# A change to a kernel

A Trainium2 kernel in raw Bass. Each change is traced through the code before it is run; then its result is given, and at the end why.

## The inputs

From the reference program:

~~~python
D_MODEL = 1024
BATCH = 1
SEQ = 256
DEPTH = 2
HEAD_DIM = 64
NA_HEADS = 8
GQA_Q_HEADS = 8
GQA_KV_HEADS = 2
GRID_W = 64
NA_WIN_ROWS = 8
NA_WIN_COLS = 16
SWA_WINDOW = 128
SWA_BLOCK = 128
ROPE_THETA = 10000.0
PEER_HEADS = 8
PEER_N_KEYS = 128
PEER_N_EXPERTS = PEER_N_KEYS * PEER_N_KEYS
PEER_TOPK = 16
PEER_KEY_DIM = 256
PEER_CHUNK = 128
N_BRANCH = 2
EPS = 1e-6
NA_WIDTH = NA_HEADS * HEAD_DIM
GQA_Q_WIDTH = GQA_Q_HEADS * HEAD_DIM
GQA_KV_WIDTH = GQA_KV_HEADS * HEAD_DIM
IN_SPLITS = (NA_WIDTH, 2 * NA_WIDTH, 3 * NA_WIDTH,
             3 * NA_WIDTH + GQA_Q_WIDTH,
             3 * NA_WIDTH + GQA_Q_WIDTH + GQA_KV_WIDTH,
             3 * NA_WIDTH + GQA_Q_WIDTH + 2 * GQA_KV_WIDTH)
IN_COLS = IN_SPLITS[-1] + N_BRANCH * D_MODEL
CTX_LEN = 256
D_MIX = D_MODEL
W_ATTN = D_MIX // 4
W_FOURIER = D_MIX // 4
W_CONV = D_MIX // 4
W_POOL = D_MIX // 4
N_Q_HEADS = W_ATTN // HEAD_DIM
N_KV_HEADS = 2
Q_PER_KV = N_Q_HEADS // N_KV_HEADS
N_FOURIER_HEADS = 4
def setup_inputs(seed=0):
    out = dict(first_inputs(seed))
    for name, value in second_inputs(seed + 1).items():
        if name != "x":
            out[name + "_2"] = value
    return out
def setup_inputs(seed=0):
    import zlib
    import numpy as np
    out = dict(_drawn_inputs(seed))
    spreads = {}
    factors = {'norm_mix': 6.101,
     'gate_bias': 8.0,
     'qk_norm': 7.759,
     'na_rpb': 3.153,
     'swa_sink': 8.0,
     'norm_ffn': 5.435,
     'g_norm1_2': 5.109,
     'g_norm2_2': 10.591,
     'q_norm_g_2': 8.0,
     'k_norm_g_2': 8.0,
     'conv_dw_b_2': 55.588,
     'conv_ln_g_2': 64.0,
     'conv_ln_b_2': 64.0,
     'pool_scale_2': 7.326}
    for name, (base, spread) in spreads.items():
        noise = np.random.default_rng([zlib.crc32(name.encode()), seed]).standard_normal(out[name].shape)
        drawn = base * np.exp(spread * noise) if base else spread * noise
        out[name] = __import__('jax').numpy.asarray(drawn.astype(out[name].dtype))
    for name, factor in factors.items():
        out[name] = (out[name] * factor).astype(out[name].dtype)
    return out
~~~

## The kernel

This version passes the check below. Parts that the changes do not touch are left out, as marked.

~~~python
import math
from contextlib import ExitStack
import numpy as np
import concourse.bass as bass
from concourse import mybir
FP32 = mybir.dt.float32
U32 = mybir.dt.uint32
ALU = mybir.AluOpType
ACT = mybir.ActivationFunctionType
AX = mybir.AxisListType
P = 128
D = 1024
KD = D // P
T = 256
TT = T // P
DEPTH = 2
EPS = 1e-6
HD = 64
NA_HEADS = 8
GQA_HEADS = 8
GRID_W = 64
GRID_H = T // GRID_W
WIN_ROWS, WIN_COLS = 8, 16
SWA_WINDOW = 128
THETA = 10000.0
KEYS = 128
TOPK = 16
PEER_HEADS = 8
HALVES = 2 * PEER_HEADS
CONV = 31
CONV_PAD = CONV // 2
POOL_WINDOWS = (2, 4, 8, 16)
D_FF = 2816
KF = D_FF // P
N_MOD = 6 * KD
SCALE = HD ** -0.5
MASKED = -1e30
BT = 16
RING = 4
N_QK1, N_V1, N_GATE = 13, 5, 2 * KD
N_FM2, N_TM2 = 9, 3
WIDE = 4
TM_WIDE = WIDE
MOD_PAD = P // WIDE
MOD_ROUNDS = N_MOD // (WIDE * WIDE)
MOD_STEPS = MOD_ROUNDS * KD
MOD_NORM, MOD_HEADS, MOD_MERGE, MOD_FFN = 4, 4, 4, 4
MOD_UNITS = range(0, N_GATE, 2)
GQA_ORDER = [h for pair in zip(range(4), range(4, 8)) for h in pair]
ATT2_ORDER = [0, 2, 1, 3]
def columns(parts):
    at, out = 0, {}
    for name, n in parts:
        out[name] = (at, n)
        at += n
    return out, at
C1, C1_N = columns([
    ("ones_d", P), ("head_mean", P), ("rot1", P), ("ident", P), ("iota16", TOPK),
    ("cos1", 2 * T), ("sin1", 2 * T), ("swa_mask", 2 * T), ("na_mask", 2 * T), ("eps", 1), ("cond", 2 * KD)]
    + [(f"{n}{l}", w) for l in range(DEPTH) for n, w in (
        ("b_mod", N_MOD), ("g_mix", KD), ("g_ffn", KD), ("g_qk", 4), ("gate_bias", N_GATE), ("sink", GQA_HEADS),
        ("sub_keys", 2 * KEYS))])
C2, C2_N = columns([
    ("ones_c", P), ("rot2", P), ("cos2", 2 * T), ("sin2", 2 * T), ("dft_d", 2 * P), ("dft_n", 2 * TT * T),
    ("pool", len(POOL_WINDOWS) * TT * T)]
    + [(f"{n}{l}", w) for l in range(DEPTH) for n, w in (
        ("g1", KD), ("g2", KD), ("g_q", 1), ("g_k", 1), ("dw_w", 2 * CONV), ("dw_b", 2),
        ("ln_g", 2), ("ln_b", 2), ("pool_scale", 2))])
TILES_MIX1 = N_MOD * KD + (N_QK1 + N_V1 + N_GATE) * KD + 2 * KD * 4 + KD * KD + HALVES * KD
TILES_L2 = (N_FM2 + TM_WIDE) * KD + 4 + 4 + 2 + KD * KD + 2 * KF * KD + KD * KF
def blocks(tiles):
    return -(-tiles // BT)
BLOCKS_L1 = blocks(TILES_MIX1)
N_BLOCKS = -(-DEPTH * (BLOCKS_L1 + blocks(TILES_L2)) // RING) * RING
SLOTS = PEER_HEADS * TOPK
PICKS = TT * SLOTS
HEADS = TT * PEER_HEADS
ROWS = 8
GROUP = 2
GROUPS = PICKS // GROUP
TILE_GROUPS = SLOTS // GROUP
Y_AT = 4
def item_table():
    at, table = 0, {}
    def add(name, n=1):
        nonlocal at
        table.setdefault(name, []).extend(range(at, at + n))
        at += n
    def attention(name, units, beside=None):
        for u in range(min(2, units)):
            add(name + "S")
        for u in range(units):
            add(name + "T")
            if u + 2 < units:
                add(name + "S")
            if beside:
                add(beside)
            add(name + "O")
    for l in range(DEPTH):
        for name, n in (("norm", 1), ("qk", 7), ("headnorm", 7), ("val", 3), ("rot", 3)):
            add(f"{name}{l}", n)
        attention(f"att{l}", N_GATE, f"gate{l}")
        add(f"branch{l}", 8)
        for name, n in (("out", 4), ("fnorm", 1), ("query", 8), ("score", 8), ("ytr", 2 * TT)):
            add(f"{name}{l}", n)
    for l in range(DEPTH):
        for name, n in (("norm2_", 1), ("fm", 9),
                        ("tm", 2 * TT), ("hn2_", 3), ("rot2_", 2)):
# ... lines 109 to 112 left out
        streams = 2 if l == 0 else 1
        for name, n in (("dft", 3 * streams), ("four", 2), ("pool", 2 * streams), ("plin", 2),
                        ("mean", 1), ("var", 1), ("pw", 2), ("out2_", 8), ("fnorm2_", 1),
                        ("ffn", 2 * KF), ("ffo", 8)):
            add(f"{name}{l}", n)
    return table
ITEMS = item_table()
def attention_order(units):
    steps = [("S", u) for u in range(min(2, units))]
    for u in range(units):
        steps.append(("T", u))
        if u + 2 < units:
            steps.append(("S", u + 2))
        steps.append(("G", u))
        steps.append(("O", u))
    return steps
def program(nc, stream, consts1, consts2, x_in, ctx_in, na_bias, experts, out):
    ctx = ExitStack()
    with ctx:
        def sb(name, shape, dt=FP32):
            return ctx.enter_context(nc.sbuf_tensor(name, shape, dt))
# ... lines 134 to 142 left out
        arena = sb("arena", [P, KEYS * T])
        work = [ctx.enter_context(nc.psum_tensor(f"work{b}", [P, 512], FP32)) for b in range(4)]
        sc_t = sb("sc_t", [P, KD, MOD_PAD])
        mod_row = sb("mod_row", [P, 2, 512])
        mods = sb("mods", [P, DEPTH, N_MOD, 2])
        acc = ctx.enter_context(nc.psum_tensor("acc", [P, 2 * D], FP32))
        y_acc = acc[:, 0:D]
        tok = acc[:, D:2 * D]
        used = [0]
        def carve(*shape):
            n = math.prod(shape)
            view = arena[:, used[0]:used[0] + n]
            used[0] += n
            assert used[0] <= KEYS * T, used[0]
            if len(shape) == 2:
                return view.rearrange("p (a b) -> p a b", b=shape[1])
            if len(shape) == 3:
                return view.rearrange("p (a b c) -> p a b c", b=shape[1], c=shape[2])
            return view
        raw1 = carve(14, T)
        sq1 = carve(7, 2 * T)
        rs1 = carve(7, 2 * T)
        qk1 = carve(14, T)
        rtmp = carve(2 * T)
        v1 = carve(TT, N_V1 * P)
        gates = carve(N_GATE, T)
        bias1 = carve(NA_HEADS, 2 * T)
        prob = carve(3, 2 * T)
        prob_t = carve(2, 2 * T)
        o1 = carve(8, T)
        merged = carve(KD, T)
        mtmp = carve(2, 2 * T)
        rnorm = carve(2 * T)
        used[0] = 0
        rows = carve(ROWS, 2 * D)
        qp = carve(HALVES, T)
        sc = carve(TT, HALVES, KEYS)
        sc_rest = carve(KEYS)
        sv = carve(2, TOPK)
        si_f = carve(2, TOPK)
        si = carve(2, TOPK).bitcast(U32)
        cand = carve(TOPK, TOPK)
        cand_rest = carve(TOPK * TOPK)
        top = carve(TOPK)
        sel = carve(TOPK).bitcast(U32)
        place_i = carve(2, TOPK).bitcast(U32)
        place_f = carve(2 * TOPK)
        eq = carve(2 * TOPK, TOPK)
        key = carve(2 * TOPK)
        expert_f = carve(TOPK)
        expert = carve(PICKS).bitcast(U32)
        expd = carve(PICKS)
        ssum = carve(HEADS)
        gate = carve(PICKS)
        dot = carve(PICKS)
        gel = carve(PICKS)
        product = carve(2, D)
        diag = carve(ROWS, P)
        y_row = carve(D)
        rnorm_f = carve(T)
# ... lines 203 to 225 left out
        used[0] = mark
        hid = carve(KF, 2 * T)
        used[0] = max(used_mix, used[0])
        mixed = x1[:, :, :].rearrange("p k t -> p (k t)")
        mix_lo = mixed.rearrange("p (k t) -> p k t", t=2 * T)
        mix_hi = h1[:, :, :].rearrange("p k t -> p (k t)").rearrange("p (k t) -> p k t", t=2 * T)
        csq = small[:, 0:4 * T].rearrange("p (a b) -> p a b", b=2 * T)
        ab = small[:, 0:4 * T].rearrange("p (a b) -> p a b", b=2 * T)
        zp = small[:, 4 * T:8 * T].rearrange("p (a b) -> p a b", b=2 * T)
        yf = y_tok[:, 0, :].rearrange("p (a b) -> p a b", b=2 * T)
        cs = y_tok[:, 1, :].rearrange("p (a b) -> p a b", b=2 * T)
        def k1(name, l=""):
            at, n = C1[f"{name}{l}"]
            return c1[:, at:at + n]
        def k2(name, l=""):
            at, n = C2[f"{name}{l}"]
            return c2[:, at:at + n]
        sems = {}
        def sem(name):
            if name not in sems:
                sems[name] = ctx.enter_context(nc.semaphore(name))
            return sems[name]
        block_full = [sem(f"block_full{s}") for s in range(RING)]
        block_free = [sem(f"block_free{s}") for s in range(RING)]
        rows_full = [sem(f"rows_full{s}") for s in range(ROWS)]
        rows_free = [sem(f"rows_free{s}") for s in range(ROWS)]
        bank_full = sem("bank_full")
        bank_free = [sem(f"bank_free{b}") for b in range(4)]
        def copied(eng, name, j):
            m = ITEMS[name][j]
            eng.wait_ge(bank_free[m % 4], m // 4 + 1)
        class Steps:
            def __init__(self, eng, name):
                self.eng, self.own, self.n = eng, f"{name}_step", {}
            def step(self, ins, name=None, last=True):
                name = name or self.own
                self.n[name] = self.n.get(name, 0) + 1
                ins.then_inc(sem(name), 1)
                if last:
                    self.eng.wait_ge(sem(name), self.n[name])
            def need(self, name, n):
                self.eng.wait_ge(sem(name), n)
            def full(self, name, j=0):
                m = ITEMS[name][j]
                self.eng.wait_ge(bank_full, m + 1)
                return work[m % 4]
            def free(self, ins, name, j=0):
                m = ITEMS[name][j]
                ins.then_inc(bank_free[m % 4], 1)
                self.eng.wait_ge(bank_free[m % 4], m // 4 + 1)
        block = ctx.enter_context(nc.Block())
# ... lines 277 to 307 left out
        def mix2(n):
            return mix_lo[:, n, :] if n < 4 else mix_hi[:, n - 4, :]
        @block.sync
        def _(sp):
            sp.dma_start(x1[:, :, :], x_in.rearrange("k p t -> p k t")).then_inc(sem("x_loaded"), 16)
            for s in range(RING):
                sp.dma_start(ring[:, s, :, :].rearrange("p a b -> p (a b)"), stream[s, :, :])\
                  .then_inc(block_full[s], 16)
            with sp.Fori(1, N_BLOCKS // RING) as i:
                for s in range(RING):
                    sp.wait_ge(block_free[s], i)
                    sp.dma_start(ring[:, s, :, :].rearrange("p a b -> p (a b)"),
                                 stream[bass.ds(i * RING + s, 1), :, :].rearrange("a p n -> p (a n)"))\
                      .then_inc(block_full[s], 16)
            copied(sp, f"ffo{DEPTH - 1}", KD - 1)
            sp.dma_start(out.rearrange("k p t -> p k t"), x2[:, :, T:2 * T]).then_inc(sem("stored"), 16)
            sp.wait_ge(sem("stored"), 16)
        @block.gpsimd
        def _(pool):
            pool.memset(sc_t[:, :, :], 0.0).then_inc(sem("sc_zero"), 1)
            pool.dma_start(c1[:, :], consts1[:, :]).then_inc(sem("c1_loaded"), 16)
            for l in range(DEPTH):
                if l:
                    copied(pool, f"ytr{l - 1}", 2 * TT - 1)
                pool.dma_start(bias1[:, :, :].rearrange("p a b -> p (a b)"), na_bias[l, :, :])\
                    .then_inc(sem("bias_loaded"), 16)
                for n in range(PICKS):
                    if n % TOPK == 0:
                        pool.wait_ge(sem(f"picked{l}"), n // TOPK + 1)
                    m = l * PICKS + n
                    if m >= ROWS:
                        pool.wait_ge(rows_free[m % ROWS], m // ROWS)
                    pool.indirect_dma_start(rows[:, m % ROWS, :], None, experts[l],
                                            bass.IndirectOffsetOnAxis(ap=expert[:, n:n + 1], axis=0))\
                        .then_inc(rows_full[m % ROWS], 16)
            copied(pool, f"ytr{DEPTH - 1}", 2 * TT - 1)
            pool.dma_start(c2[:, :], consts2[:, :]).then_inc(sem("c2_loaded"), 16)
            pool.dma_start(x2[:, :, 0:T], ctx_in.rearrange("k p t -> p k t")).then_inc(sem("ctx_loaded"), 16)
            pool.memset(glu[:, :, :, :], 0.0).then_inc(sem("glu_zero"), 1)
        @block.tensor
        def _(pe):
            at = [0]
            owed = []
            def mm(o, w, r, start=True, stop=True, inc=None, **kw):
                ins = nc.tensor.matmul(o, w, r, start=start, stop=stop, **kw)
                if inc is not None:
                    ins.then_inc(inc, 1)
                elif owed:
                    ins.then_inc(owed.pop(0), 1)
                return ins
            def tile():
                b, j = divmod(at[0], BT)
                if j == 0:
                    pe.wait_ge(block_full[b % RING], 16 * (b // RING + 1))
                at[0] += 1
                return ring[:, b % RING, j, :]
            def read(n=1):
                for end in range(at[0] - n + 1, at[0] + 1):
                    if end % BT == 0:
                        owed.append(block_free[(end // BT - 1) % RING])
            def tiles(n):
                b, j = divmod(at[0], BT)
                assert j + n <= BT
                if j == 0:
                    pe.wait_ge(block_full[b % RING], 16 * (b // RING + 1))
                at[0] += n
                return ring[:, b % RING, j:j + n, :].rearrange("p a b -> p (a b)")
            def align():
                n = -at[0] % BT
                at[0] += n
                read(n)
            def bank(name, j=0):
                m = ITEMS[name][j]
                if m >= 4:
                    pe.wait_ge(bank_free[m % 4], m // 4)
                return work[m % 4]
            def group(o, n_k, rhs, last, first=None):
                for k in range(n_k):
                    w = tile()
                    if first:
                        pe.wait_ge(sem(first[0]), first[1] * (k + 1))
                    read_inc = last and k == n_k - 1
                    mm(o, w, rhs(k), k == 0, k == n_k - 1, inc=bank_full if read_inc else None)
                    read()
            def pairs(name, n_tiles, n_k, rhs, first=None):
                for j in range(-(-n_tiles // 2)):
                    b = bank(name, j)
                    m = min(2, n_tiles - 2 * j)
                    for a in range(m):
                        for k in range(n_k):
                            if first and j == 0 and a == 0:
                                pe.wait_ge(sem(first), k + 1)
                            mm(b[:, a * T:(a + 1) * T], tile(), rhs(k), k == 0, k == n_k - 1,
                               inc=bank_full if (a == m - 1 and k == n_k - 1) else None)
                            read()
            def square_sum(name, ready, ones, src, n_k, cols):
                b = bank(name)
                pe.wait_ge(sem(ready), 1)
                for k in range(n_k):
                    mm(b[:, 0:cols], ones, src(k), k == 0, k == n_k - 1,
                       inc=bank_full if k == n_k - 1 else None)
            def transpose_to(o, src, ident, inc=None):
                ins = nc.tensor.transpose(o, src, ident)
                if inc is not None:
                    ins.then_inc(inc, 1)
            def attention(name, units, prob_, prob_t_, ready, beside=None, more=None):
                pe.wait_ge(sem(ready[0]), ready[1])
# ... lines 415 to 445 left out
            for l in range(DEPTH):
                mod_at = [0]
                def mod_steps(n):
                    for _ in range(n):
                        r, k = divmod(mod_at[0], KD)
                        mod_at[0] += 1
                        if r + k == 0:
                            pe.wait_ge(sem("cond_silu"), 1)
                        for c in range(WIDE):
                            mm(acc[c * MOD_PAD:(c + 1) * MOD_PAD, r * 512:(r + 1) * 512], sc_t[:, k, :], tiles(WIDE),
                               k == 0, k == KD - 1,
                               inc=sem(f"mod_full{l}") if (k == KD - 1 and c == WIDE - 1) else None,
                               skip_group_check=True)
                            read(WIDE)
                def mod_turn(r):
                    pe.wait_ge(sem(f"mod_row{l}"), r + 1)
                    if r:
                        pe.wait_ge(sem(f"mod_set{l}"), r)
                    for i in range(WIDE):
                        o = (MOD_ROUNDS * WIDE + i) * P
                        transpose_to(acc[:, o:o + P], mod_row[:, r % 2, i * P:(i + 1) * P], k1("ident"),
                                     sem(f"mod_turned{l}") if i == WIDE - 1 else None)
                square_sum(f"norm{l}", f"sq_mix{l}", k1("ones_d"), lambda k: h1[:, k, :], KD, T)
                mod_steps(MOD_NORM)
                pairs(f"qk{l}", N_QK1, KD, lambda k: h1[:, k, :], first=f"h_mix{l}")
                for j in range(7):
                    w = 2 * T if j < 6 else T
                    b = bank(f"headnorm{l}", j)
                    pe.wait_ge(sem(f"sq_head{l}"), j + 1)
                    mm(b[:, 0:w], k1("head_mean"), sq1[:, j, 0:w], inc=bank_full)
                wide = [bank(f"val{l}", t) for t in range(TT)]
                for k in range(KD):
                    w = tiles(WIDE)
                    for t in range(TT):
                        mm(wide[t][:, :], h1[:, k, t * P:(t + 1) * P], w, k == 0, k == KD - 1,
                           inc=bank_full if k == KD - 1 else None)
                    read(WIDE)
                b = bank(f"val{l}", TT)
                ws = [tile() for _ in range(KD)]
                for t in range(TT):
                    for k in range(KD):
                        mm(b[:, t * P:(t + 1) * P], h1[:, k, t * P:(t + 1) * P], ws[k], k == 0, k == KD - 1,
                           inc=bank_full if (t == TT - 1 and k == KD - 1) else None)
                read(KD)
                mod_steps(MOD_HEADS)
                for j in range(3):
# ... lines 492 to 494 left out
                    src = qk1[:, 8 + 2 * j:10 + 2 * j, :].rearrange("p a b -> p (a b)")
                    mm(b[:, 0:w], k1("rot1"), src[:, 0:w], inc=bank_full)
                attention(f"att{l}", units1(l), prob, prob_t, (f"rotated{l}", 3, f"val{l}", TT),
                          f"gate{l}", mod_steps)
# ... lines 499 to 515 left out
                for j in range(8):
# ... lines 517 to 519 left out
                    for a in range(4):
                        hp = 4 * quad + a
                        mm(b[:, a * KEYS:(a + 1) * KEYS], qp[:, hp, t * P:(t + 1) * P],
                           sk[:, (hp % 2) * KEYS:(hp % 2 + 1) * KEYS], inc=bank_full if a == 3 else None)
                def add_up(t):
                    for a in range(2):
                        b = bank(f"ytr{l}", 2 * t + a)
                        pe.wait_ge(sem(f"y_row{l}"), 2 * t + a + 1)
                        for i in range(4):
                            transpose_to(b[:, i * P:(i + 1) * P], y_row[:, (4 * a + i) * P:(4 * a + i + 1) * P],
                                         k1("ident"), bank_full if i == 3 else None)
                for t in range(TT):
                    if t:
                        pe.wait_ge(sem(f"dotted{l}"), t * TILE_GROUPS)
                    else:
                        pe.wait_ge(sem(f"mod_set{l}"), MOD_ROUNDS)
                    for k in range(KD):
                        transpose_to(tok[:, k * P:(k + 1) * P], h1[:, k, t * P:(t + 1) * P], k1("ident"),
                                     sem(f"tok{l}") if k == KD - 1 else None)
                    if t:
                        pe.wait_ge(sem(f"y_row{l}"), 2 * t)
                    for j in range(SLOTS):
                        if t and j == Y_AT:
                            add_up(t - 1)
                        n = t * SLOTS + j
                        s = (l * PICKS + n) % ROWS
                        pe.wait_ge(sem(f"weighed{l}"), n + 1)
                        for a in range(2):
                            mm(y_acc[:, a * 512:(a + 1) * 512], diag[:, s, :], rows[:, s, D + a * 512:D + (a + 1) * 512],
                               j == 0, j == SLOTS - 1, inc=rows_free[s] if a else None)
                add_up(TT - 1)
            pe.wait_ge(sem("c2_loaded"), 16)
            for l in range(DEPTH):
                lo = 0 if l == 0 else T
                n_c = 2 * T - lo
                square_sum(f"norm2_{l}", f"sq2_{l}", k1("ones_d"), lambda k: h2[:, k, :], KD, 2 * T)
                for n in range(N_FM2):
                    c = 0 if n == 2 else lo
                    b = bank(f"fm{l}", n)
                    group(b[:, c:2 * T], KD, lambda k: h2[:, k, c:2 * T], True,
                          (f"h2_{l}", 2) if n == 0 else None)
                ws = [tiles(TM_WIDE) for _ in range(KD)]
                for t in range(2 * TT):
                    n = (N_TM2 if t >= lo // P else 1) * P
                    b = bank(f"tm{l}", t)
                    for k in range(KD):
                        mm(b[:, 0:n], h2[:, k, t * P:(t + 1) * P], ws[k][:, 0:n], k == 0, k == KD - 1,
                           inc=bank_full if k == KD - 1 else None)
                read(KD * TM_WIDE)
                for j in range(3):
                    c = 0 if j == 2 else lo
                    b = bank(f"hn2_{l}", j)
                    pe.wait_ge(sem(f"sq_head2_{l}"), j + 1)
                    mm(b[:, c:2 * T], k1("head_mean"), sq2[:, j, c:2 * T], inc=bank_full)
                for j in range(2):
                    b = bank(f"rot2_{l}", j)
                    pe.wait_ge(sem(f"qk_normed2_{l}"), 2 + j)
                    for a in range(2 - j):
                        mm(b[:, a * T:(a + 1) * T], k2("rot2"), raw2[:, 2 * j + a, T:2 * T],
                           inc=bank_full if a == 1 - j else None)
                if l == 0:
# ... lines 581 to 585 left out
                for s in range(lo // T, 2):
                    i0 = 3 * (s - lo // T)
                    for t in range(TT):
                        b = bank(f"dft{l}", i0 + t)
                        for a in range(2):
                            mm(b[:, a * T:(a + 1) * T], f2[:, a, s * T + t * P:s * T + (t + 1) * P],
                               k2("dft_d"), inc=bank_full if a == 1 else None)
                    b = bank(f"dft{l}", i0 + 2)
                    copied(pe, f"dft{l}", i0 + 1)
                    for a in range(2):
                        for t in range(TT):
                            for part in range(2):
                                c = (2 * t + part) * T
                                mm(b[:, a * T:(a + 1) * T],
                                   ab[:, t, (2 * a + part) * P:(2 * a + part + 1) * P], dn[:, c:c + T],
                                   t + part == 0, t + part == 2,
# ... lines 602 to 606 left out
                copied(pe, f"tm{l}", 2 * TT - 1)
                pm = k2("pool")
                for s in range(lo // T, 2):
                    for c in range(2):
                        b = bank(f"pool{l}", 2 * (s - lo // T) + c)
                        for a in range(2):
                            for t in range(TT):
                                o = ((2 * c + a) * TT + t) * T
                                mm(b[:, a * T:(a + 1) * T], p2[:, s * TT + t, c * P:(c + 1) * P],
                                   pm[:, o:o + T], t == 0, t == TT - 1,
                                   inc=bank_full if a + t == 2 else None)
                for c in range(2):
                    b = bank(f"plin{l}", c)
                    copied(pe, f"pool{l}", 2 * (n_c // T) - 1)
                    group(b[:, lo:2 * T], 1, lambda k: zp[:, c, lo:2 * T], True)
                b = bank(f"mean{l}")
                pe.wait_ge(sem(f"conv{l}"), 2)
                for k in range(2):
                    mm(b[:, lo:2 * T], k2("ones_c"), cv[:, k, lo:2 * T], k == 0, k == 1,
                       inc=bank_full if k else None)
                b = bank(f"var{l}")
                pe.wait_ge(sem(f"csq{l}"), 2)
                for k in range(2):
                    mm(b[:, lo:2 * T], k2("ones_c"), csq[:, k, lo:2 * T], k == 0, k == 1,
                       inc=bank_full if k else None)
                pe.wait_ge(sem(f"cs{l}"), 2)
# ... lines 633 to 654 left out
            for s in range(RING):
                pe.wait_ge(block_full[s], at_end)
        def flat(ap):
            return ap.rearrange("p a b -> p (a b)")
        @block.scalar
        def _(act):
            A = Steps(act, "act")
            f = nc.scalar.activation
            def attention(name, units, prob_, prob_t_, beside=None):
                def exps(u):
                    un = units[u]
                    nq, nk, s = len(un["q"]), un["nk"], u % 3
                    A.need(f"{name}_score", u + 1)
                    if un["sink"] is not None:
                        for g in range(nq):
                            A.step(f(sink_e[:, s, g:g + 1], un["sink"], ACT.Exp, bias=neg_mx[:, s, g:g + 1]))
                    for g in range(nq):
                        c = prob_[:, s, g * nk:(g + 1) * nk]
                        A.step(f(c, c, ACT.Exp, bias=neg_mx[:, s, g:g + 1], accum_out=total[:, s, g:g + 1]),
                               f"{name}_exp")
# ... lines 675 to 690 left out
            for l in range(DEPTH):
                def mod_copy(r):
                    A.need(f"mod_full{l}", r + 1)
                    if r >= 2:
                        A.need(f"mod_turned{l}", r - 1)
                    A.step(f(mod_row[:, r % 2, :], acc[:, r * 512:(r + 1) * 512], ACT.Copy), f"mod_row{l}")
# ... lines 697 to 735 left out
                def gates_of(h):
                    c = slice(h * TOPK, (h + 1) * TOPK)
                    A.need(f"logit{l}", h + 1)
                    A.step(f(expd[:, c], expd[:, c], ACT.Exp, accum_out=ssum[:, h:h + 1]), f"expd{l}")
                gates_of(0)
                gates_of(1)
                for q in range(GROUPS):
# ... lines 743 to 748 left out
                    if (q + 1) % TILE_GROUPS == 0:
                        m = l * PICKS + (q + 1) * GROUP - 1
                        act.wait_ge(rows_free[m % ROWS], m // ROWS + 1)
                        for a in range(2):
                            o = slice(a * 512, (a + 1) * 512)
# ... lines 754 to 766 left out
                def shift(scaled, done, chunk, s0):
                    for k in range(KD):
                        for s in range(s0, 2):
                            A.need(scaled, k * (2 - s0) + s - s0 + 1)
                            c = h2[:, k, cols[s]]
                            A.step(f(c, c, ACT.Identity, bias=mod[:, chunk * KD + k, s:s + 1]), done, last=False)
# ... lines 773 to 843 left out
        def _(dve):
            V = Steps(dve, "dve")
            v = nc.vector
            def stt(o, a, s, b, op0=ALU.mult, op1=ALU.mult):
                return v.scalar_tensor_tensor(o, a, s, b, op0, op1)
            def attention(name, units, prob_):
# ... lines 850 to 865 left out
                def normalise(u):
                    un = units[u]
                    nq, nk, s = len(un["q"]), un["nk"], u % 3
                    V.need(f"{name}_exp", sum(len(units[x]["q"]) for x in range(u + 1)))
                    if un["sink"] is not None:
                        V.step(v.tensor_tensor(total[:, s, 0:nq], total[:, s, 0:nq], sink_e[:, s, 0:nq], ALU.add))
                    V.step(v.reciprocal(total[:, s, 0:nq], total[:, s, 0:nq]))
                    for g in range(nq):
                        c = prob_[:, s, g * nk:(g + 1) * nk]
                        ins = v.tensor_scalar(c, c, total[:, s, g:g + 1], None, ALU.mult)
                        if g == nq - 1:
                            V.step(ins, f"{name}_prob")
# ... lines 878 to 883 left out
            for l in range(DEPTH):
                def normalise_features(item, r, g, done):
                    copied(dve, item, 0)
                    V.step(v.reciprocal(r, r))
                    for k in range(KD):
                        V.step(stt(h1[:, k, :], x1[:, k, :], g[:, k:k + 1], r), done, last=False)
                def mod_set(r):
                    n = WIDE * WIDE
                    V.need(f"mod_turned{l}", r + 1)
                    b = acc[:, MOD_ROUNDS * 512:(MOD_ROUNDS + 1) * 512]
                    V.step(v.tensor_tensor(mods[:, l, r * n:(r + 1) * n, :].rearrange("p (c i) s -> p c i s", c=WIDE),
                                           b.rearrange("p (i c z) -> p c i z", i=WIDE, c=WIDE)[:, :, :, 0:2],
                                           k1("b_mod", l)[:, r * n:(r + 1) * n].rearrange("p (c i) -> p c i", c=WIDE)
                                           .unsqueeze(3).broadcast_to([P, WIDE, WIDE, 2]), ALU.add), f"mod_set{l}")
                normalise_features(f"norm{l}", rnorm[:, 0:T], k1("g_mix", l), f"h_mix{l}")
                V.need("bias_loaded", 16 * (l + 1))
                for h in range(NA_HEADS):
                    V.step(v.tensor_tensor(bias1[:, h, :], bias1[:, h, :], k1("na_mask"), ALU.add))
# ... lines 902 to 909 left out
                for j in range(3):
                    w = 2 * T if j < 2 else T
                    b = V.full(f"rot{l}", j)
                    q = flat(qk1[:, 8 + 2 * j:10 + 2 * j, :])[:, 0:w]
                    V.free(v.tensor_tensor(rtmp[:, 0:w], b[:, 0:w], k1("sin1")[:, 0:w], ALU.mult), f"rot{l}", j)
                    V.step(v.tensor_tensor(q, q, k1("cos1")[:, 0:w], ALU.mult))
                    V.step(v.tensor_tensor(q, q, rtmp[:, 0:w], ALU.add), f"rotated{l}")
                attention(f"att{l}", units1(l), prob)
                mod_set(0)
                for j in range(4):
                    m = flat(merged[:, 2 * j:2 * j + 2, :])
                    b = V.full(f"branch{l}", 2 * j)
                    V.need(f"gated{l}", 4 * (j + 1))
                    V.free(v.tensor_tensor(m, b[:, :], flat(gates[:, 2 * j:2 * j + 2, :]), ALU.mult),
                           f"branch{l}", 2 * j)
                    b = V.full(f"branch{l}", 2 * j + 1)
                    V.free(v.tensor_tensor(mtmp[:, 0, :], b[:, :], flat(gates[:, KD + 2 * j:KD + 2 * j + 2, :]),
                                           ALU.mult), f"branch{l}", 2 * j + 1)
                    V.step(v.tensor_tensor(m, m, mtmp[:, 0, :], ALU.add), f"merged{l}")
                def add_to_residual(item):
                    for j in range(4):
                        b = V.full(item, j)
                        c = flat(x1[:, 2 * j:2 * j + 2, :])
                        V.free(v.tensor_tensor(c, b[:, :], c, ALU.add), item, j)
# ... lines 934 to 937 left out
                def top16(values, rest, src, indices):
                    V.step(v.max(values[:, 0:8], src))
                    V.step(v.max_index(indices[:, 0:8], values[:, 0:8], src))
                    V.step(v.match_replace(rest, values[:, 0:8], src, -3.0e38))
                    V.step(v.max(values[:, 8:16], rest))
                    V.step(v.max_index(indices[:, 8:16], values[:, 8:16], rest))
                def rank(n):
# ... lines 945 to 956 left out
                    V.step(v.tensor_single_scalar(place_i[:, 0, :], sel, 4, ALU.logical_shift_right), last=False)
                    V.step(v.tensor_single_scalar(place_i[:, 1, :], sel, 15, ALU.bitwise_and))
                    V.step(v.tensor_copy(place_f, flat(place_i[:, :, :])))
                    V.step(v.tensor_tensor(eq[:, :, :], place_f.unsqueeze(2).broadcast_to([P, 2 * TOPK, TOPK]),
                                           k1("iota16").unsqueeze(1).broadcast_to([P, 2 * TOPK, TOPK]), ALU.is_equal))
                    yield
                    four = eq[:, :, :].rearrange("p (a k) b -> p a k b", a=2)
                    V.step(v.tensor_tensor(four, four, si_f[:, :, :].unsqueeze(2).broadcast_to([P, 2, TOPK, TOPK]),
                                           ALU.mult))
                    V.step(v.tensor_reduce(key, eq[:, :, :], AX.X, ALU.add))
                    yield
                    V.step(stt(expert_f, key[:, 0:TOPK], float(KEYS), key[:, TOPK:2 * TOPK], ALU.mult, ALU.add))
                    V.step(v.tensor_copy(expert[:, c], expert_f), f"picked{l}")
                    V.step(v.tensor_scalar(expd[:, c], top, top[:, 0:1], None, ALU.subtract), f"logit{l}")
                    yield
                def gates_of(n):
                    c = slice(n * TOPK, (n + 1) * TOPK)
                    V.need(f"expd{l}", n + 1)
                    V.step(v.reciprocal(ssum[:, n:n + 1], ssum[:, n:n + 1]))
                    V.step(v.tensor_scalar(gate[:, c], expd[:, c], ssum[:, n:n + 1], None, ALU.mult))
                def dots(q):
                    V.need(f"tok{l}", q // TILE_GROUPS + 1)
                    for n in range(q * GROUP, (q + 1) * GROUP):
                        m = l * PICKS + n
                        V.need(f"rows_full{m % ROWS}", 16 * (m // ROWS + 1))
                        ins = v.scalar_tensor_tensor(product[:, n % 2, :], rows[:, m % ROWS, 0:D], 1.0, tok, ALU.mult,
                                                     ALU.mult, accum_out=dot[:, n:n + 1])
                    V.step(ins, f"dotted{l}")
                def weigh(q):
                    V.need(f"gelu{l}", q + 1)
                    for n in range(q * GROUP, (q + 1) * GROUP):
                        v.tensor_scalar(diag[:, (l * PICKS + n) % ROWS, :], k1("ident"), gel[:, n:n + 1],
                                        gate[:, n:n + 1], ALU.mult, ALU.mult).then_inc(sem(f"weighed{l}"), 1)
                def add_up(t):
                    for a in range(2):
                        b = V.full(f"ytr{l}", 2 * t + a)
                        o = x1[:, 4 * a:4 * a + 4, t * P:(t + 1) * P]
                        V.free(v.tensor_tensor(o, b[:, :].rearrange("p (a b) -> p a b", b=P), o, ALU.add),
                               f"ytr{l}", 2 * t + a)
                for n in range(2):
                    for _ in rank(n):
                        pass
                for q in range(GROUPS):
                    n, part = divmod(q * GROUP, TOPK)
                    if part == 0:
                        gates_of(n)
                        ranking = rank(n + 2) if n + 2 < HEADS else iter(())
                    if q % TILE_GROUPS == 0 and q:
                        weigh(q - 1)
                    dots(q)
                    next(ranking, None)
                    if q % TILE_GROUPS:
                        weigh(q - 1)
                    if q % TILE_GROUPS == Y_AT and q > Y_AT:
                        add_up(q // TILE_GROUPS - 1)
                weigh(GROUPS - 1)
                add_up(TT - 1)
            V.need("c2_loaded", 16)
            V.step(v.tensor_copy(x2[:, :, T:2 * T], x1[:, :, :]), "x_copied")
            for l in range(DEPTH):
                lo = 0 if l == 0 else T
                c = slice(lo, 2 * T)
                cols = [slice(s * T, (s + 1) * T) for s in range(2)]
                mod = mods[:, l, :, :]
                for gs, g, chunk in ((gs1, "g1", 1), (gs2, "g2", 4)):
                    V.step(stt(gs[:, :, :], mod[:, chunk * KD:(chunk + 1) * KD, :], 1.0,
                               k2(g, l).unsqueeze(2).broadcast_to([P, KD, 2]), ALU.add, ALU.mult))
                def normalise_streams(item, gs, done, s0):
                    copied(dve, item, 0)
                    r = rnorm2[:, s0 * T:2 * T]
                    V.step(v.reciprocal(r, r))
                    for k in range(KD):
                        for s in range(s0, 2):
                            V.step(stt(h2[:, k, cols[s]], x2[:, k, cols[s]], gs[:, k, s:s + 1],
                                       rnorm2[:, cols[s]]), done, last=False)
                normalise_streams(f"norm2_{l}", gs1, f"hs2_{l}", 0)
                V.need("glu_zero", 1)
                for n in range(2):
                    copied(dve, f"fm{l}", 7 + n)
                    for s in range(lo // T, 2):
                        V.step(v.tensor_tensor(glu[:, n, s, CONV_PAD:CONV_PAD + T], ca[:, n, cols[s]],
                                               cv[:, n, cols[s]], ALU.mult))
                for j in range(3):
                    cj = slice(0 if j == 2 else lo, 2 * T)
# ... lines 1041 to 1044 left out
                for j in range(2):
                    m = 2 - j
                    b = V.full(f"rot2_{l}", j)
                    q = raw2[:, 2 * j:2 * j + m, T:2 * T]
                    wide = lambda ap: ap[:, 0:m * T].rearrange("p (a b) -> p a b", b=T)
                    V.free(v.tensor_tensor(wide(rtmp2), wide(b), wide(k2("sin2")), ALU.mult), f"rot2_{l}", j)
                    V.step(v.tensor_tensor(q, q, wide(k2("cos2")), ALU.mult))
                    V.step(v.tensor_tensor(q, q, wide(rtmp2), ALU.add), f"rotated2_{l}")
                if l == 0:
                    attention(f"attc{l}", units2(False), prob2)
                attention(f"attx{l}", units2(True), prob2)
                for n in range(2):
                    w = k2("dw_w", l)[:, n * CONV:(n + 1) * CONV]
                    o = cv[:, n, c].rearrange("p (a b) -> p a b", b=T)
                    for j in range(CONV):
                        src = glu[:, n, lo // T:2, j:j + T]
                        if j == 0:
                            V.step(v.tensor_scalar(o, src, w[:, 0:1], k2("dw_b", l)[:, n:n + 1],
                                                   ALU.mult, ALU.add))
                        else:
                            V.step(stt(o, src, w[:, j:j + 1], o, ALU.mult, ALU.add),
                                   f"conv{l}" if j == CONV - 1 else None)
                b = V.full(f"mean{l}")
# ... lines 1068 to 1071 left out
                for n in range(2):
                    V.step(v.tensor_tensor(cv[:, n, c], cv[:, n, c], rnorm2[:, c], ALU.mult), f"conv_normed{l}")
                def add_gated(item, chunk):
                    for n in range(KD):
                        b = V.full(item, n)
                        for s in range(lo // T, 2):
                            o = x2[:, n, cols[s]]
                            ins = stt(o, b[:, cols[s]], mod[:, chunk * KD + n, s:s + 1], o, ALU.mult, ALU.add)
                            if s:
                                V.free(ins, item, n)
# ... lines 1082 to 1089 left out
def tiles_of(w, order):
    k, n = w.shape
    t = w.reshape(k // P, P, n // P, P)
    t = t.transpose(2, 0, 1, 3) if order == "n" else t.transpose(0, 2, 1, 3)
    return t.reshape(-1, P, P)
def head_columns(start, order):
    return [start + h * HD + d for h in order for d in range(HD)]
# ... lines 1097 to 1099 left out
    def put(w, order="n"):
        parts.append(tiles_of(w, order))
    def align():
        n = sum(p.shape[0] for p in parts)
        if n % BT:
            parts.append(np.zeros((-n % BT, P, P), np.float32))
# ... lines 1106 to 1110 left out
        def mod_steps(n):
            parts.append(mod_tiles[mod_at[0] * WIDE * WIDE:(mod_at[0] + n) * WIDE * WIDE])
            mod_at[0] += n
# ... lines 1114 to 1175 left out
def per_partition(v):
    return v.reshape(-1, P).T
def pack(table, width, values):
    out = np.zeros((P, width), np.float32)
    for name, (at, n) in table.items():
        out[:, at:at + n] = values[name]
    return out
def first_constants(a):
# ... lines 1184 to 1191 left out
    v["rot1"] = np.kron(np.eye(2), rot).T
    v["ident"] = np.eye(P)
    v["iota16"] = np.tile(np.arange(TOPK), (P, 1))
    inv = (np.float32(THETA) ** (-np.arange(half, dtype=np.float32) / half)).astype(np.float32)
    ang = (np.arange(T, dtype=np.float32)[None, :] * inv[:, None]).astype(np.float32)
    v["cos1"] = np.tile(np.cos(ang), (4, 2))
    v["sin1"] = np.tile(np.sin(ang), (4, 2))
    q = np.arange(P)[:, None]
    k = np.arange(T)[None, :]
    v["swa_mask"] = np.concatenate(
        [np.where(np.abs(t * P + q - k) <= SWA_WINDOW, 0.0, MASKED) for t in range(TT)], axis=1)
    c = np.arange(GRID_W)
    cs = np.clip(c - WIN_COLS // 2, 0, GRID_W - WIN_COLS)
    inside = (c[None, :] >= cs[:, None]) & (c[None, :] < cs[:, None] + WIN_COLS)
    v["na_mask"] = np.tile(np.where(inside, 0.0, MASKED), (2, 2 * GRID_H))
    v["eps"] = np.full((P, 1), EPS)
    v["cond"] = np.stack([per_partition(a["c_ctx_2"]), per_partition(a["c_2"][0])], axis=2).reshape(P, 2 * KD)
    for l in range(DEPTH):
        v[f"b_mod{l}"] = per_partition(a["b_mod_2"][l])
        v[f"g_mix{l}"] = per_partition(a["norm_mix"][l])
        v[f"g_ffn{l}"] = per_partition(a["norm_ffn"][l])
        v[f"g_qk{l}"] = np.tile(a["qk_norm"][l].T, (2, 1))
        v[f"gate_bias{l}"] = per_partition(a["gate_bias"][l].reshape(-1))
        v[f"sink{l}"] = np.tile(a["swa_sink"][l][GQA_ORDER], (P, 1))
        v[f"sub_keys{l}"] = a["peer_sub_keys"][l].transpose(2, 0, 1).reshape(P, 2 * KEYS)
    return pack(C1, C1_N, v)
def second_constants(a):
# ... lines 1219 to 1228 left out
    col = (np.arange(T) % GRID_W).astype(np.float32)
    ang = np.concatenate([inv[:, None] * row, inv[:, None] * col], axis=0).astype(np.float32)
    ang = np.repeat(ang, 2, axis=0)
    v["cos2"] = np.tile(np.cos(ang), (2, 2))
    v["sin2"] = np.tile(np.sin(ang), (2, 2))
    turn = 2 * np.pi * np.outer(np.arange(HD), np.arange(HD)) / HD
    v["dft_d"] = np.concatenate([np.kron(np.eye(2), np.cos(turn)), np.kron(np.eye(2), np.sin(turn))], axis=1)
    turn = 2 * np.pi * (np.outer(np.arange(T), np.arange(T)) % T) / T
    norm = 1.0 / math.sqrt(T * HD)
    v["dft_n"] = np.concatenate(
        [m[t * P:(t + 1) * P] for t in range(TT) for m in (np.cos(turn) * norm, -np.sin(turn) * norm)], axis=1)
    pools = []
    s = np.arange(T)[:, None]
    t_ = np.arange(T)[None, :]
    for win in POOL_WINDOWS:
# ... lines 1244 to 1246 left out
        pools += [m[t * P:(t + 1) * P] for t in range(TT)]
    v["pool"] = np.concatenate(pools, axis=1)
    for l in range(DEPTH):
        v[f"g1{l}"] = per_partition(a["g_norm1_2"][l])
        v[f"g2{l}"] = per_partition(a["g_norm2_2"][l])
        v[f"g_q{l}"] = np.tile(a["q_norm_g_2"][l], 2)[:, None]
        v[f"g_k{l}"] = np.tile(a["k_norm_g_2"][l], 2)[:, None]
        v[f"dw_w{l}"] = a["conv_dw_w_2"][l].T.reshape(2, P, CONV).transpose(1, 0, 2).reshape(P, 2 * CONV)
        v[f"dw_b{l}"] = per_partition(a["conv_dw_b_2"][l])
        v[f"ln_g{l}"] = per_partition(a["conv_ln_g_2"][l])
        v[f"ln_b{l}"] = per_partition(a["conv_ln_b_2"][l])
        v[f"pool_scale{l}"] = per_partition(a["pool_scale_2"][l])
    return pack(C2, C2_N, v)
def bias_array(rpb):
    tok = np.arange(T)
    r, c = tok // GRID_W, tok % GRID_W
    dr = r[None, :] - r[:, None] + WIN_ROWS - 1
    dc = np.clip(c[None, :] - c[:, None] + WIN_COLS - 1, 0, 2 * WIN_COLS - 2)
    full = rpb[:, :, dr, dc].reshape(DEPTH, NA_HEADS, TT, P, T)
    return full.transpose(0, 3, 1, 2, 4).reshape(DEPTH, P, NA_HEADS * TT * T)
def kernel(**inputs):
    import concourse.bacc as bacc
    from concourse.bass_utils import run_bass_kernel_spmd
    a = {name: np.asarray(value) for name, value in inputs.items()}
    arrays = {
        "stream": stream_array(a),
        "consts1": first_constants(a),
        "consts2": second_constants(a),
        "x_in": a["x"][0].T.reshape(KD, P, T),
        "ctx_in": a["ctx_2"][0].T.reshape(KD, P, T),
        "na_bias": bias_array(a["na_rpb"]),
        **{f"experts{l}": np.concatenate([a["peer_down"][l], a["peer_up"][l]], axis=1) for l in range(DEPTH)},
    }
    arrays = {name: np.ascontiguousarray(value) for name, value in arrays.items()}
    nc = bacc.Bacc("TRN2", target_bir_lowering=False, num_devices=1)
    args = [nc.dram_tensor(name, value.shape, FP32, kind="ExternalInput").ap() for name, value in arrays.items()]
    out = nc.dram_tensor("out", (KD, P, T), FP32, kind="ExternalOutput").ap()
    program(nc, *args[:6], args[6:], out)
    r = run_bass_kernel_spmd(nc, [arrays], core_ids=[0])
    return np.ascontiguousarray(r.results[0]["out"].reshape(D, T).T.reshape(1, T, D))
~~~

## The check

Each version is built for the chip and then run in the instruction-level simulator with its race detector on. The run must end, and the outputs must be finite and agree with the reference within bounds. A version can fail by a data race, a semaphore race, a deadlock, NaN or inf, wrong values, a read of memory that it has not written, or a refusal by the build. The simulator fills memory that was never written with NaN and refuses most reads of bytes that still belong to an earlier tile.

## Change 1, to the kernel above

~~~diff
--- before.py
+++ after.py
@@ -77,6 +77,7 @@
 HEADS = TT * PEER_HEADS
 ROWS = 8
 GROUP = 2
+UP_BEHIND = 2
 GROUPS = PICKS // GROUP
 TILE_GROUPS = SLOTS // GROUP
 Y_AT = 4
@@ -174,7 +175,8 @@
         mtmp = carve(2, 2 * T)
         rnorm = carve(2 * T)
         used[0] = 0
-        rows = carve(ROWS, 2 * D)
+        down = carve(ROWS, D)
+        up = carve(ROWS, D)
         qp = carve(HALVES, T)
         sc = carve(TT, HALVES, KEYS)
         sc_rest = carve(KEYS)
@@ -247,7 +249,8 @@
             return sems[name]
         block_full = [sem(f"block_full{s}") for s in range(RING)]
         block_free = [sem(f"block_free{s}") for s in range(RING)]
-        rows_full = [sem(f"rows_full{s}") for s in range(ROWS)]
+        down_full = [sem(f"down_full{s}") for s in range(ROWS)]
+        up_full = [sem(f"up_full{s}") for s in range(ROWS)]
         rows_free = [sem(f"rows_free{s}") for s in range(ROWS)]
         bank_full = sem("bank_full")
         bank_free = [sem(f"bank_free{b}") for b in range(4)]
@@ -331,15 +334,25 @@
                     copied(pool, f"ytr{l - 1}", 2 * TT - 1)
                 pool.dma_start(bias1[:, :, :].rearrange("p a b -> p (a b)"), na_bias[l, :, :])\
                     .then_inc(sem("bias_loaded"), 16)
+                def fetch_up(n):
+                    m = l * PICKS + n
+                    if m >= ROWS:
+                        pool.wait_ge(rows_free[m % ROWS], m // ROWS)
+                    pool.indirect_dma_start(up[:, m % ROWS, :], None, experts[2 * l + 1],
+                                            bass.IndirectOffsetOnAxis(ap=expert[:, n:n + 1], axis=0))\
+                        .then_inc(up_full[m % ROWS], 16)
                 for n in range(PICKS):
                     if n % TOPK == 0:
                         pool.wait_ge(sem(f"picked{l}"), n // TOPK + 1)
-                    m = l * PICKS + n
-                    if m >= ROWS:
-                        pool.wait_ge(rows_free[m % ROWS], m // ROWS)
-                    pool.indirect_dma_start(rows[:, m % ROWS, :], None, experts[l],
+                    if n >= ROWS:
+                        pool.wait_ge(sem(f"dotted{l}"), (n - ROWS) // GROUP + 1)
+                    pool.indirect_dma_start(down[:, (l * PICKS + n) % ROWS, :], None, experts[2 * l],
                                             bass.IndirectOffsetOnAxis(ap=expert[:, n:n + 1], axis=0))\
-                        .then_inc(rows_full[m % ROWS], 16)
+                        .then_inc(down_full[(l * PICKS + n) % ROWS], 16)
+                    if n >= UP_BEHIND:
+                        fetch_up(n - UP_BEHIND)
+                for n in range(PICKS - UP_BEHIND, PICKS):
+                    fetch_up(n)
             copied(pool, f"ytr{DEPTH - 1}", 2 * TT - 1)
             pool.dma_start(c2[:, :], consts2[:, :]).then_inc(sem("c2_loaded"), 16)
             pool.dma_start(x2[:, :, 0:T], ctx_in.rearrange("k p t -> p k t")).then_inc(sem("ctx_loaded"), 16)
@@ -544,8 +557,9 @@
                         n = t * SLOTS + j
                         s = (l * PICKS + n) % ROWS
                         pe.wait_ge(sem(f"weighed{l}"), n + 1)
+                        pe.wait_ge(up_full[s], 16 * ((l * PICKS + n) // ROWS + 1))
                         for a in range(2):
-                            mm(y_acc[:, a * 512:(a + 1) * 512], diag[:, s, :], rows[:, s, D + a * 512:D + (a + 1) * 512],
+                            mm(y_acc[:, a * 512:(a + 1) * 512], diag[:, s, :], up[:, s, a * 512:(a + 1) * 512],
                                j == 0, j == SLOTS - 1, inc=rows_free[s] if a else None)
                 add_up(TT - 1)
             pe.wait_ge(sem("c2_loaded"), 16)
@@ -978,14 +992,17 @@
                     V.need(f"tok{l}", q // TILE_GROUPS + 1)
                     for n in range(q * GROUP, (q + 1) * GROUP):
                         m = l * PICKS + n
-                        V.need(f"rows_full{m % ROWS}", 16 * (m // ROWS + 1))
-                        ins = v.scalar_tensor_tensor(product[:, n % 2, :], rows[:, m % ROWS, 0:D], 1.0, tok, ALU.mult,
+                        V.need(f"down_full{m % ROWS}", 16 * (m // ROWS + 1))
+                        ins = v.scalar_tensor_tensor(product[:, n % 2, :], down[:, m % ROWS, :], 1.0, tok, ALU.mult,
                                                      ALU.mult, accum_out=dot[:, n:n + 1])
                     V.step(ins, f"dotted{l}")
                 def weigh(q):
                     V.need(f"gelu{l}", q + 1)
                     for n in range(q * GROUP, (q + 1) * GROUP):
-                        v.tensor_scalar(diag[:, (l * PICKS + n) % ROWS, :], k1("ident"), gel[:, n:n + 1],
+                        m = l * PICKS + n
+                        if m >= ROWS:
+                            V.need(f"rows_free{m % ROWS}", m // ROWS)
+                        v.tensor_scalar(diag[:, m % ROWS, :], k1("ident"), gel[:, n:n + 1],
                                         gate[:, n:n + 1], ALU.mult, ALU.mult).then_inc(sem(f"weighed{l}"), 1)
                 def add_up(t):
                     for a in range(2):
@@ -1275,7 +1292,7 @@
         "x_in": a["x"][0].T.reshape(KD, P, T),
         "ctx_in": a["ctx_2"][0].T.reshape(KD, P, T),
         "na_bias": bias_array(a["na_rpb"]),
-        **{f"experts{l}": np.concatenate([a["peer_down"][l], a["peer_up"][l]], axis=1) for l in range(DEPTH)},
+        **{f"experts_{n}{l}": a[f"peer_{n}"][l] for l in range(DEPTH) for n in ("down", "up")},
     }
     arrays = {name: np.ascontiguousarray(value) for name, value in arrays.items()}
     nc = bacc.Bacc("TRN2", target_bir_lowering=False, num_devices=1)
~~~

### Trace

1. Hunks in diff order.
   - `UP_BEHIND = 2`: a new constant.
   - `rows = carve(ROWS, 2 * D)` becomes `down` and `up`, each `carve(ROWS, D)`.
   - `rows_full` becomes `down_full` and `up_full`, eight semaphores each.
   - Pool: two gathers per pick. The down gather waits on `dotted{l}`. The up gather runs two picks behind and waits on `rows_free`.
   - PE: waits on `up_full[s]` and reads `up[:, s, ...]`.
   - DVE `dots`: waits on `down_full` and reads `down`.
   - DVE `weigh`: gains a wait on `rows_free` before writing `diag`.
   - Host: four expert arrays instead of two concatenated ones.

2. Space and offsets. `rows` was 8 x 2048 = 16384 columns. `down` is [0, 8192) and `up` is [8192, 16384). `qp` still starts at 16384 and every later carve keeps its place. No growth.

3. Expert arguments. The comprehension runs `for l` outside and `for n in ("down", "up")` inside, so the order is down0, up0, down1, up1. Six arrays precede them, and `args[6:]` has four entries. `experts[2 * l]` is down and `experts[2 * l + 1]` is up. Each row was formerly half of a 2048-wide concatenation, so it is 1024 wide now, matching `down[:, s, :]` and `up[:, s, :]` at [128, 1024]. The PE formerly read from column `D + a * 512` and now reads `a * 512` of `up`: the same numbers.

4. Can a down gather overwrite a row still being read? For n=8 the wait is `dotted >= (8-8)//2+1 = 1`; slot 0 held pick 0, read by `dots(0)`. For n=9 the value is again 1, and slot 1 held pick 1 of the same group. For n=137 the value is 129//2+1 = 65, and pick 129 is in group 64. For n=255 it is 247//2+1 = 124, and pick 247 is in group 123. Only the second instruction of a group increments, but the Trainium skill's PSUM page states that the VectorE queue is strict FIFO, so the first read is over too. Every count fits.

5. The first eight picks of layer 1 have no `dotted` wait. Is their slot free? The wait at n=0 is `picked1 >= 1`. DVE raises it in `rank(0)` of layer 1, after every `dots` of layer 0 on the same engine, each closed by a `V.step`. Before that, `copied(pool, "ytr0", 2 * TT - 1)` also orders Pool behind the end of layer 0. The mixing buffers sharing [0, 8192) (`raw1`, `sq1`, part of `rs1`) are consumed ahead of the scores that ranking reads, though parts of those lines are left out. The old first gathers of a layer had only the same `picked` gate against those buffers. Nothing is newly exposed.

6. Up slots. `fetch_up(n)` waits `rows_free[m % 8] >= m // 8`. For m=8: at least 1, raised by pick 0's second matmul. For m=256, slot 0: at least 32, and layer 0 gives slot 0 exactly 256/8 = 32 increments. Matmuls complete in program order, so the a=0 read is over as well. `up` covers `qk1`, `rtmp`, `v1` and the first 256 columns of `gates`; Pool has passed `picked{l} >= 1` before any up gather.

7. Reads of `up`. The PE waits `up_full[s] >= 16 * (M // 8 + 1)` with M = l*256+n. Pick 0: 16. Pick 255 of layer 1: M=511, slot 7, 16*64 = 1024, and 64 gathers go to that slot. Could a later gather's partial increments meet the count early? The next gather to slot s needs the `rows_free` increment that follows this very read, so one gather per semaphore is in flight. `down_full` has the same property through `dotted`. The DMA page's warning about two transfers sharing a semaphore is respected.

8. `diag`. Formerly a full row implied a free slot, because Pool waited on `rows_free` before the gather; that chain is gone from the down side. Does `weigh` restore it? For m=8 it waits `rows_free0 >= 1`, after pick 0's matmuls have read `diag[:, 0, :]`. For m=256 it waits 32. For m=511 slot 7 waits 63, reached by pick 503. `V.need` makes f"rows_free{m % ROWS}", the name the semaphore was created with. Each of the two writes has its own wait, and `weighed` still counts one per pick. The riskiest gap opened by the split is closed here.

9. Does the new Pool order cycle? Pool at iteration n sits first in down n (dotted for n-8), then in up n-2 (PE done with n-10).
   - n=10: up 8 needs pick 0 done. That needs `weigh(0)`, which follows `dots(1)`, needing down 3: issued. Up 0 was issued at n=2.
   - General: `weigh(q)` follows `dots(q+1)`, which needs down 2q+3. Pool stuck at n needs q=(n-10)//2, so down at most n-7: issued earlier.
   - The new DVE wait: `weigh(q)` needs PE through pick 2q-7. Its up gather is issued at iteration 2q-5, and `dots(q+1)` has already proved Pool past the down of 2q+3.
   - Head boundary: at n=16h Pool waits `picked` h+1 while up 16h-2 and 16h-1 are unissued. `rank(h)` advances in head h-2, where the latest `weigh` needs PE picks well below 16h-16. No dependence, as far as the printed part of `rank` shows.

10. The tile boundary. DVE at q=64 runs `weigh(63)` before `dots(64)`; it needs PE through pick 119. PE finishes pick 127 with up 127, issued at iteration 129: down 129 needs dotted 61, and up 127 needs pick 119 done. `picked >= 9` came during head 6. Then PE needs dotted 64 (done), writes `tok`, and waits `y_row` 2, which ACT raises after pick 127's `rows_free`. DVE goes on to q=68: down 137 needs dotted 65. `weigh(67)` needs pick 127 done. Pool may stall on up 136 at iteration 138, needing pick 128; PE issues picks 128 to 131 before `add_up(0)`. DVE then takes `add_up(0)`. Progress holds.

11. The tail. After the loop, up 254 and 255 wait for picks 246 and 247: `weigh(123)` follows `dots(124)`, needing down 249. `weigh(127)` needs picks 246 and 247. Both are met, and no gather is left unawaited: PE takes all 256 up rows.

12. Does late reading of `expert` collide? `expert` holds all 256 columns, each head its own 16. Layer 1's rewrite comes after PE awaited every up row of layer 0. `fetch_up` uses `l` within its own iteration, so the binding is right.

13. Semaphore total: eight more. Many names lie in left-out lines, so the total cannot be formed here; printed names suggest room. The skill gives no Pool queue bound that sixteen outstanding gathers plainly exceed.

14. Weighing. No fault was met in slots, counts, widths or ordering. The riskiest new access is the `diag` write no longer covered by the gather's wait; `V.need(f"rows_free{m % ROWS}", m // ROWS)` closes it. The remaining doubt is in unseen lines. The forecast is that it passes.

Verdict before the run: it passes the check (chance of passing: 90 in 100).

### Result

The version passed the check. It also gave the right result on a Trainium2 chip.

## Why change 1 passed

A near version failed with a data race:

~~~text
RaceCondition: Single-core race (core 0)
WRITE(arena) without proper synchronization with prior op READ(arena) which is PE instruction #826, but this WRITE is only synchronized with PE instructions through #824.
Prior Instruction I-5292 :  PE Matmult out=[dt.float32@acc_set+512:[[2048, 128], [1, 512]]] in=[dt.float32@arena_set+9728:[[32768, 128], [1, 512]], dt.float32@arena_set+29440:[[32768, 128], [1, 128]]] start_tensor_calc=False stop_tensor_calc=False tile_size=(128, 128) tile_position=(0, 0)  update:S[rows_free1]++1
[cut]
~~~

From that version to this one:

~~~diff
--- before.py
+++ after.py
@@ -1000,5 +1000,8 @@
                     V.need(f"gelu{l}", q + 1)
                     for n in range(q * GROUP, (q + 1) * GROUP):
-                        v.tensor_scalar(diag[:, (l * PICKS + n) % ROWS, :], k1("ident"), gel[:, n:n + 1],
+                        m = l * PICKS + n
+                        if m >= ROWS:
+                            V.need(f"rows_free{m % ROWS}", m // ROWS)
+                        v.tensor_scalar(diag[:, m % ROWS, :], k1("ident"), gel[:, n:n + 1],
                                         gate[:, n:n + 1], ALU.mult, ALU.mult).then_inc(sem(f"weighed{l}"), 1)
                 def add_up(t):
~~~

The easiest place to break is `diag`. Before the split, `dots` waited for a full row whose gather had waited on `rows_free`, so the slot's last matmuls had already read `diag`. For its slot, the down gather now waits only on `dotted`.

What remains is indirect. `dots(q+1)` needs down 2q+3, and Pool issues that after up 2q, whose `fetch_up` waited for pick 2q-8. In that steady order, `weigh(q)` is covered for its even slot but not its odd slot, which needs pick 2q-7.

The near version's message fits this. Carving the arena puts `up` at 8192 and `diag` at 29312. The read operands 9728 and 29440 are therefore slot 1 of `up` (second half) and slot 1 of `diag`, and the matmul increments `rows_free1`. The write is ordered through PE #824, likely slot 0's second matmul, but the read is #826. The write is cut from the message. In the expert phase the only writes to those two slots are the `up` gather, which waits on `rows_free` in both versions, and `weigh`'s `diag` write, the only code the two versions differ in; so it is `weigh`'s.

`V.need(f"rows_free{m % ROWS}", m // ROWS)` before each `diag` write closes it. The code decides the case: that semaphore rises on the second matmul of the slot. The Trainium skill's tensor-engine page says matmuls complete in program order, so the first is over too.

The trace in hindsight. Step 8 decided it and named the right line. No count is false, but two phrases need a qualification and one list is short. Step 8: "that chain is gone from the down side" is true of a row's own gather, but Pool's order still covers pick 2q-8 in the steady case, and the message shows a sync through #824. Step 13: the skill does print a GPSIMD queue depth of 8, but it does not tie that to outstanding gathers, so no bound is plainly exceeded. Step 6 leaves the last 2560 columns of `rs1` out of what `up` covers; the same `picked` gate stands before them. The slot, wait and deadlock counts of steps 4 to 11 recount correctly. Steps 5 and 9 leaned on left-out lines (mixing buffers, part of `rank`), and step 13 on an unformed semaphore total. The pass settles these in the simulator; the chip result is separate evidence for that run.

To carry over. When one gather is split into two with different slot waits, list every buffer that relied on the old wait, here `diag`, and check each slot of a group, because order carried through another queue may cover the even one and miss the odd one.
